# A change to a kernel

A Trainium2 kernel in Tile. Each change is traced through the code before it is run; then its result is given, and at the end why.

## The inputs

From the reference program:

~~~python
D_MODEL = 1024
BATCH = 1
SEQ = 2048
DEPTH = 1
HG_HEADS = 8
HG_DK = 128
HG_DV = D_MODEL // HG_HEADS
HG_CHUNK = 64
RET_HEADS = 8
RET_DV = D_MODEL // RET_HEADS
RET_DK = RET_DV // 2
RET_CHUNK = 128
ROPE_BASE = 10000.0
EPS = 1e-6
HG_Q = HG_HEADS * HG_DK
HG_V = HG_HEADS * HG_DV
RET_Q = RET_HEADS * RET_DK
RET_V = RET_HEADS * RET_DV
SPLITS = [HG_Q, HG_Q, HG_V, HG_V, RET_Q, RET_Q, RET_V, RET_V, D_MODEL, D_MODEL]
D_IN = sum(SPLITS)
kernel_name = "hybrid_hgrn2_retention_gated_block"
_drawn_inputs = setup_inputs
def setup_inputs(seed: int = 0) -> dict:
    key = jax.random.key(seed)
    ks = jax.random.split(key, 12)
    f32 = jnp.float32
    x = jax.random.normal(ks[0], (BATCH, SEQ, D_MODEL), f32)
    c = jax.random.normal(ks[1], (BATCH, D_MODEL), f32)
    norm_g = 1.0 + 0.05 * jax.random.normal(ks[2], (DEPTH, D_MODEL), f32)
    w_ada = 0.5 * D_MODEL ** -0.5 * jax.random.normal(ks[3], (DEPTH, D_MODEL, 3 * D_MODEL), f32)
    b_ada = 0.02 * jax.random.normal(ks[4], (DEPTH, 3 * D_MODEL), f32)
    w_in = D_MODEL ** -0.5 * jax.random.normal(ks[5], (DEPTH, D_MODEL, D_IN), f32)
    hg_lb_logits = 0.5 * jax.random.normal(ks[6], (DEPTH + 1, HG_Q), f32)
    hg_norm_g = 1.0 + 0.05 * jax.random.normal(ks[7], (DEPTH, HG_V), f32)
    ret_norm_g = 1.0 + 0.05 * jax.random.normal(ks[8], (DEPTH, RET_V), f32)
    w_out = D_MODEL ** -0.5 * jax.random.normal(ks[9], (DEPTH, D_MODEL, D_MODEL), f32)
    final_g = 1.0 + 0.05 * jax.random.normal(ks[10], (D_MODEL,), f32)
    return {"x": x, "c": c, "norm_g": norm_g, "w_ada": w_ada, "b_ada": b_ada,
            "w_in": w_in, "hg_lb_logits": hg_lb_logits, "hg_norm_g": hg_norm_g,
            "ret_norm_g": ret_norm_g, "w_out": w_out, "final_g": final_g}
def setup_inputs(seed=0):
    import zlib
    import numpy as np
    out = dict(_drawn_inputs(seed))
    spreads = {}
    factors = {'norm_g': 4.096, 'b_ada': 3.833, 'hg_lb_logits': 8.0, 'hg_norm_g': 8.0, 'ret_norm_g': 8.0}
    for name, (base, spread) in spreads.items():
        noise = np.random.default_rng([zlib.crc32(name.encode()), seed]).standard_normal(out[name].shape)
        drawn = base * np.exp(spread * noise) if base else spread * noise
        out[name] = __import__('jax').numpy.asarray(drawn.astype(out[name].dtype))
    for name, factor in factors.items():
        out[name] = (out[name] * factor).astype(out[name].dtype)
    return out
~~~

## The kernel

This version passes the check below. Parts that the changes do not touch are left out, as marked.

~~~python
from contextlib import ExitStack, contextmanager
from itertools import chain
import concourse.bass as bass
import concourse.tile as tile
from concourse import mybir
from concourse.masks import make_identity
from concourse._compat import with_exitstack
F32 = mybir.dt.float32
F32R = mybir.dt.float32r
I32 = mybir.dt.int32
U8 = mybir.dt.uint8
AF = mybir.ActivationFunctionType
ALU = mybir.AluOpType
AX = mybir.AxisListType
PSUM = bass.MemoryType.PSUM
DRAM = bass.MemoryType.DRAM
EPS = 1e-6
D = 1024
L = 2048
P = 128
KT = D // P
H = 8
NP = H // 2
SB = 1024
NSB = L // SB
BLK = 512
NBLK = SB // BLK
CH = SB // P
NA = 28
# ... lines 30 to 57 stand in the diff
    nc = tc.nc
    V, S, G = nc.vector, nc.scalar, nc.gpsimd
    class InOrder:
        def matmul(self, **kw):
            return tc.keep_in_program_order(nc.tensor.matmul(**kw))
        def transpose(self, **kw):
            return tc.keep_in_program_order(nc.tensor.transpose(**kw))
    PE = InOrder()
    cpool = ctx.enter_context(tc.tile_pool(name="cpool", bufs=1))
    apool = ctx.enter_context(tc.tile_pool(name="apool", bufs=1))
    wpool = ctx.enter_context(tc.tile_pool(name="wpool", bufs=1))
    upool = ctx.enter_context(tc.tile_pool(name="upool", bufs=1))
    dpool = ctx.enter_context(tc.tile_pool(name="dpool", bufs=1, space=DRAM))
    pp = ctx.enter_context(tc.tile_pool(name="pp", bufs=1, space=PSUM))
    small = {"o": 2, "lv": 1, "x0": 1, "x1": 1, "v": 1}
    def bank(name, tag):
        return pp.tile([P, 512], F32, name=name, tag=tag, bufs=small[tag])
    def tmp(name, cols=512):
        return upool.tile([P, cols], F32, name=name, tag="tp", bufs=NTP)
    def dram(name, shape):
        return dpool.tile(shape, F32, name=name, tag=name)
    def const(name, shape, src, dt=F32):
# ... lines 80 to 83 left out
    def const_(name, shape, src, dt=F32):
# ... lines 85 to 87 left out
    NC = 4 * NBLK
# ... lines 89 to 96 left out
        G.tensor_copy(out=dmsk, in_=m32[:, 64:66].unsqueeze(1).broadcast_to([P, NC, 2]))
        for t, src in lates:
            nc.sync.dma_start(out=t, in_=src)
        V.tensor_scalar(out=epsx, in0=epsx, scalar1=float(P), scalar2=None, op0=ALU.mult)
        V.tensor_scalar(out=gnt, in0=gnt, scalar1=float(P) ** 0.5, scalar2=None, op0=ALU.mult)
    ident = cpool.tile([P, P], F32, name="ident", tag="ident")
# ... lines 103 to 108 left out
    xrows = []
    xwhere = [("f", 1)] + [("k", 2)] * 2 + [("q", 2)] * 2 + [("A", NA)] * 3
    for t in range(8):
        tag, bufs = xwhere[t]
        n = {"f": 2 * 513, "k": 1025, "q": 1024, "A": 1024}[tag]
        pool = apool if tag == "A" else upool
        xrows.append(pool.tile([P, n], F32, name=f"xrow{t}", tag=tag, bufs=bufs)[:, 0:1024])
# ... lines 116 to 118 left out
        load_rows(t)
    ng = const("ng", [P, KT], a["ng_t"])
    bad = const("bad", [P, 2 * KT], a["bada_t"])
# ... lines 122 to 127 stand in the diff
    V.tensor_scalar(out=bad[:, KT : 2 * KT], in0=bad[:, KT : 2 * KT], scalar1=1.0, scalar2=None, op0=ALU.add)
    def lower_bounds():
        lbt = tmp("lbt", 4 * H)
        V.tensor_tensor(out=lbt[:, 0:H], in0=lg[:, 0:H], in1=lg[:, H : 2 * H], op=ALU.max)
        V.tensor_tensor(out=lbt[:, H : 2 * H], in0=lg[:, 0:H], in1=lbt[:, 0:H], op=ALU.subtract)
        V.tensor_tensor(out=lbt[:, 2 * H : 3 * H], in0=lg[:, H : 2 * H], in1=lbt[:, 0:H], op=ALU.subtract)
        S.activation(out=lbt[:, H : 3 * H], in_=lbt[:, H : 3 * H], func=AF.Exp)
        V.tensor_tensor(out=lbt[:, 3 * H : 4 * H], in0=lbt[:, H : 2 * H], in1=lbt[:, 2 * H : 3 * H], op=ALU.add)
# ... lines 136 to 141 stand in the diff
            G.tensor_scalar(out=ss, in0=ss, scalar1=n * EPS, scalar2=None, op0=ALU.add)
        else:
            G.tensor_tensor(out=ss, in0=ss, in1=eps, op=ALU.add)
        G.tensor_tensor(out=dst, in0=ss, in1=mhalf.broadcast_to([P, w]), op=ALU.pow)
    epsx = const_("epsx", [P, H], a["epsx"])
# ... lines 147 to 156 stand in the diff
            self.lanes = []
            self.side = []
            self.late = []
# ... lines 160 to 180 left out
        def post(self, wait, fn):
            self.posts.append((self.now + wait, fn))
        def deliver(self, all_=False):
            some = False
            for x in list(self.posts):
                if all_ or x[0] <= self.now:
                    self.posts.remove(x)
                    x[1]()
                    some = True
            return some
# ... lines 191 to 221 left out
    bg = Background()
    held = {}
    def take(tag, cap):
        n = 0
        while held.get(tag, 0) >= cap:
            bg.force()
            n += 1
            if n > 400:
                raise RuntimeError(f"no {tag} is freed")
        if n:
            print("forced", tag, n)
        held[tag] = held.get(tag, 0) + 1
    def give(tag, n=1):
        held[tag] -= n
    combos = {}
    CNAMES = ("A11", "A12", "A22", "S1", "S3", "S2", "S4")
    def halves(t):
        return t[:, 0, :], t[:, 1, :]
    def a_tile(name):
        return halves(apool.tile([P, 2, 512], F32R, name=name, tag="A", bufs=NA))
    def split_into(t, src):
# ... lines 243 to 251 stand in the diff
        use("S3", h21)
        V.tensor_tensor(out=h11, in0=h22, in1=h11, op=ALU.subtract)
        use("S2", h11)
        V.tensor_tensor(out=h12, in0=h12, in1=h11, op=ALU.add)
        use("S4", h12)
    def resident(sb, j):
        def use(nm, src):
# ... lines 259 to 264 stand in the diff
        made = []
        for i in range(2):
            w = apool.tile([P, 1024], F32, name=f"wa{kt}_{i}", tag="A", bufs=NA)
# ... lines 268 to 270 left out
    def row_of_c():
        scb = apool.tile([P, 1024], F32, name="scb", tag="A", bufs=NA)
# ... lines 273 to 284 left out
    def ada(kt, ws, scb):
        m = mods[:, 2 * kt : 2 * kt + 2]
        for i in range(2):
            w = ws[i]
            V.tensor_tensor_reduce(
                out=w, in0=w, in1=scb, scale=1.0, scalar=bad[:, i * KT + kt : i * KT + kt + 1], op0=ALU.mult, op1=ALU.add,
                accum_out=m[:, i : i + 1],
            )
        V.scalar_tensor_tensor(
            out=m[:, 1:2], in0=m[:, 1:2], scalar=float(D) ** 0.5, in1=ng[:, kt : kt + 1], op0=ALU.mult, op1=ALU.mult
        )
        modp[kt], amul[kt] = m[:, 0:1], m[:, 1:2]
    def wsrc(q, b):
        kind, n = QUADS[q][1:]
        k, side = 2 * (b // 2), b % 2
        src, col = {
            "a": (lambda: a["w_a"][n // 2], 2 * (n % 2) + side),
            "v": (lambda: a["w_c"][n // 2], n % 2 + 2 * side),
            "b": (lambda: a["w_b"][n], side),
            "A": (lambda: a["w_d"][n], 2 * side),
            "B": (lambda: a["w_d"][n], 1 + 2 * side),
        }[kind]
# ... lines 307 to 313 stand in the diff
            self.parts = {}
# ... lines 315 to 330 stand in the diff
                nc.scalar.dma_start(out=as_src(t), in_=wsrc(q, {11: 0, 12: 2}.get(b, b)))
                self.nload += 1
        def have(self, q, b):
            while (q, b) not in self.raw:
                if not self.free:
                    raise RuntimeError(f"no weight tile for {QUADS[q]} {b}")
                self.load(0)
            return self.raw[q, b]
        def drop(self, q, b):
            del self.raw[q, b]
            self.free += 1
        def add(self, out, x, y):
            V.tensor_tensor(out=out, in0=x, in1=y, op=ALU.add)
        def split(self, t):
# ... lines 345 to 360 stand in the diff
                    y = [z.rearrange("p (k two h d) -> p two k h d", k=4, h=2, two=2) for z in t]
                    for two in range(2):
                        split_into([z[:, two] for z in y], x[:, two])
# ... lines 364 to 378 stand in the diff
        def pump(self, upto):
            while self.nsplit < min(upto, len(seq)):
                m, q = seq[self.nsplit]
                self.split(halves(wpool.tile([P, 2, 512], F32R, name=f"b{m}_{q}", tag="bw", bufs=NBW)))
    PRIO = 400
    W = Weights()
    ACOMBO = {1: "A11", 2: "A12", 3: "S4", 4: "A22", 5: "S1", 6: "S2", 7: "S3"}
    xb, yb, vb = {}, {}, {}
    def product_step(ps, m, q, j, first, last):
        sb = QUADS[q][0]
        at = combos[sb, ACOMBO[m], j]
        bt = W.parts[m, q]
        at_j = j % 2 * 2 + j // 2
        ls = [z[:, at_j * P : (at_j + 1) * P] for z in bt]
        for n, (x, y) in enumerate(((0, 0), (0, 1), (1, 0))):
            PE.matmul(
                out=ps, lhsT=ls[x], rhs=at[y], start=first and n == 0, stop=last and n == 2,
                skip_group_check=True,
            )
# ... lines 398 to 400 left out
        t = upool.tile([P, 512], F32, name=nm, tag="cc", bufs=NCC)
        S.activation(out=t, in_=ps, func=AF.Copy)
# ... lines 403 to 429 left out
    def xtag(q):
        return f"x{q % 2}"
# ... lines 432 to 449 left out
    hdone, rdone, vsent, rsent, usent, gsent, hfin = {}, {}, {}, {}, {}, {}, {}
    us = {}
    vd = {(h, sb): dram(f"vd{h}_{sb}", [SB, P]) for h in range(H) for sb in range(NSB)}
# ... lines 453 to 464 stand in the diff
            take_a(sb, n, ch, tb, z)
        elif kind == "v":
            take_v(sb, n, ch, tb, z)
        elif kind == "b":
            take_b(sb, n, ch, tb, z)
        else:
            take_g(sb, n, "AB".index(kind), ch, tb, z)
    def take_a(sb, h, ch, tb, z):
# ... lines 473 to 480 left out
            fkq[h, sb] = (f, k, q)
        f, k, q = fkq[h, sb]
# ... lines 483 to 493 stand in the diff
        if (ch, tb) == (0, 1):
            bg.lanes.append(tree(h, sb, f, k, q))
            bg.lanes.append(hgrn_out(h, sb))
    def take_v(sb, h, s, tb, z):
        y = tmp(f"vt{s}_{h}_{sb}_{tb}")
        V.transpose(out=y, in_=z)
        dst = (vdr[h // 2, sb][h % 2] if s else vd[h, sb])[tb * BLK : (tb + 1) * BLK, :]
        def store():
            for i in range(4):
                nc.sync.dma_start(
                    out=dst[:, 32 * i : 32 * i + 32].rearrange("(b a) j -> a b j", a=32),
# ... lines 505 to 511 stand in the diff
    def tables():
        for i, nm in enumerate(("cos", "sin")):
            x, y = tmp(f"tab{i}"), tmp(f"tabt{i}")
# ... lines 515 to 526 left out
    def load_rot(q, tb):
        b = QUADS[q][0] * NBLK + tb
        ct, sn = tmp(f"ct{q}_{tb}"), tmp(f"sn{q}_{tb}")
        sl = slice(b * BLK, (b + 1) * BLK)
        nc.sync.dma_start(out=ct, in_=lin[0, :, sl].unsqueeze(0).broadcast_to([4, 32, BLK]))
        for two in range(2):
            nc.sync.dma_start(
                out=sn[64 * two : 64 * two + 64, :], in_=lin[1 + two, :, sl].unsqueeze(0).broadcast_to([2, 32, BLK])
            )
        rots[tb] = ct, sn
    def take_b(sb, p, s, tb, z):
        b = sb * NBLK + tb
        nm = f"{s}_{p}_{b}"
        ct, sn = rots[tb]
        sw = tmp(f"sw{nm}")
        r = tmp(f"ro{nm}") if (s, tb) == (0, 1) else z
        V.tensor_tensor(out=sw[64:128, :], in0=z[0:64, :], in1=sn[0:64, :], op=ALU.mult)
# ... lines 544 to 566 stand in the diff
        n = 0
        while usent.get((s, h, b), bg.now) > bg.now - 5.0:
            bg.force()
            n += 1
            if n > 400:
# ... lines 572 to 582 stand in the diff
        nm = f"{s}_{h}_{b}"
        if ch == 0:
            sg = tmp(f"sz{nm}")
# ... lines 586 to 593 left out
        else:
            S.activation(out=z, in_=z, func=AF.Sigmoid)
            if tb == 1:
                gpart[1] = z
# ... lines 598 to 606 stand in the diff
        else:
            m = half.pop((h, b))
            V.tensor_tensor(out=m, in0=m, in1=u, op=ALU.add)
# ... lines 610 to 616 stand in the diff
        NU = NBLK
        f0 = upool.tile([P, NU], F32, name=f"f0{nm}", tag="f0", bufs=2)
        V.tensor_copy(out=f0, in_=f[:, :, 0])
        kk = k[:, 0 : NU * 512]
# ... lines 621 to 623 left out
        V.tensor_tensor(out=qk0, in0=q16[:, :, 0], in1=k16[:, :, 0], op=ALU.mult)
# ... lines 625 to 629 left out
        for li in range(7):
# ... lines 631 to 698 left out
            if m == 8:
                for r0 in range(0, P, 32):
# ... lines 701 to 731 stand in the diff
        for i in range(n):
            S.activation(out=junk, in_=pos[i], func=AF.Square, accum_out=ss[:, i : i + 1])
# ... lines 734 to 746 stand in the diff
            nc.sync.dma_start(out=st, in_=std[h])
# ... lines 748 to 776 stand in the diff
                while True:
                    ahead(n)
                    if n in age and bg.now >= age[n] + 6.0:
# ... lines 780 to 782 left out
                po = bank(f"poh{h}_{gc}", "o")
                sl = slice(n * P, (n + 1) * P)
# ... lines 785 to 790 left out
                if gc == 0:
                    V.tensor_copy(out=st, in_=po[:, P : 2 * P])
                elif not last:
# ... lines 794 to 802 stand in the diff
                        hfin[h, sb] = True
                        hnext[0] = (h + 1) % H
# ... lines 805 to 809 left out
    hnext = [0]
    rnext = [(0, 0)]
    def retention(p, sb):
        h0 = 2 * p
        g0 = sb * CH
        while rnext[0] != (sb, p):
            yield True
        rs = upool.tile([P, P], F32, name=f"rs{p}_{sb}", tag="rs", bufs=1)
        if sb:
            nc.sync.dma_start(out=rs, in_=rstd_d[p])
        qks, kzs, vrs, scms, age, u = {}, {}, {}, {}, {}, {}
        rows = [slice(64 * j, 64 * j + 64) for j in range(2)]
        dT = upool.tile([P, 256], F32, name=f"dT{p}_{sb}", tag="dT", bufs=1)
        nc.sync.dma_start(out=dT, in_=a["dT"][:, h0 * P : (h0 + 2) * P])
        def fetch(n):
            g = g0 + n
            qks[n] = upool.tile([P, 2, P], F32, name=f"rqk{p}_{g}", tag="rqk", bufs=NQP)
            sl = slice(n * P, (n + 1) * P)
            nc.sync.dma_start(out=qks[n], in_=rd[p, sb][:, :, sl].rearrange("s p t -> p s t"))
# ... lines 829 to 838 stand in the diff
            while nf < CH and nf <= n + 1:
                b = sb * NBLK + nf // 4
# ... lines 841 to 843 left out
                fetch(nf)
                nf += 1
# ... lines 846 to 856 stand in the diff
            last = g == L // P - 1
# ... lines 858 to 863 stand in the diff
                vb_ = [vrs[m][:, j, :] for j in range(2)]
                po = bank(f"por{p}_{g}", "o")
                pos = [po[:, 0:P], pt[:, 1, P : 2 * P]]
# ... lines 867 to 871 left out
                if not last:
                    for j, r in enumerate(rows):
                        PE.matmul(out=x[r, :], lhsT=kzs[m][:, r], rhs=vb_[j], start=True, stop=True)
# ... lines 875 to 880 stand in the diff
                        out=rs, in0=rs, scalar=gC[:, p : p + 1], in1=x, op0=ALU.mult, op1=ALU.add
                    )
# ... lines 883 to 885 left out
                for j in range(2):
                    PE.matmul(
# ... lines 888 to 900 stand in the diff
                        nc.sync.dma_start(out=rstd_d[p], in_=rs)
            n += 1
# ... lines 903 to 905 left out
        for tb in range(NBLK):
            b = sb * NBLK + tb
            rb = upool.tile([P, 512], F32, name=f"rb{b}", tag="mu", bufs=4)
            for t in range(4):
                ss = upool.tile([P, 2], F32, name=f"xss{b}_{t}", tag="ss", bufs=4)
# ... lines 911 to 950 left out
    def change_h(sb):
        for nm in ("A12", "S1", "A11", "S4", "S2", "S3", "A22"):
            for j in range(4):
# ... lines 954 to 956 left out
                split_into(t, x)
                yield
# ... lines 959 to 973 stand in the diff
        def turned(tb, kt):
            ps = bank(f"xps{tb}_{kt}", ("lv", "v")[tb])
            for n in range(4):
# ... lines 977 to 1031 stand in the diff
        for kt in range(KT):
            w = tmp(f"wg{j}_{kt}")
            nc.sync.dma_start(out=w, in_=a["w_gate"][j, kt])
# ... lines 1035 to 1042 left out
        for _ in range(2):
            yield
        ps = bank(f"gps{j}", "lv")
        PE.matmul(out=ps, lhsT=ones, rhs=acc, start=True, stop=True)
        V.tensor_tensor(out=acc, in0=ps, in1=bgt, op=ALU.add)
        nc.sync.dma_start(out=gated[j], in_=acc)
    def load_wo():
        for nh in range(2):
            gate[nh] = upool.tile([P, 512], F32, name=f"gate{nh}", tag="mu", bufs=4)
            nc.sync.dma_start(out=gate[nh], in_=gated[nh])
            for kt in range(KT):
                w = tmp(f"wr{kt}_{nh}")
                nc.sync.dma_start(out=w, in_=a["w_o"][kt // 2, nh][:, kt % 2, :])
                t = wod[kt, nh] = a_tile(f"wo{kt}_{nh}")
                V.tensor_tensor(out=w, in0=w, in1=gate[nh], op=ALU.mult)
# ... lines 1058 to 1070 left out
    def out_half(t, nh):
        if nh == 0:
            xts[t] = apool.tile([P, 1024], F32, name=f"xo{t}", tag="A", bufs=NA)
            nc.sync.dma_start(out=xts[t], in_=a["x"][t * P : (t + 1) * P, :])
            sss[t] = upool.tile([P, 2], F32, name=f"oss{t}", tag="ss", bufs=4)
        xh = [xts[t][:, i * 512 : (i + 1) * 512] for i in range(2)]
        ss = sss[t]
        fg = pro["fg"]
        ps = bank(f"ops{t}_{nh}", ("x0", "x1", "v")[pro["n"] % 3])
        pro["n"] += 1
        for kt in range(KT):
# ... lines 1082 to 1088 left out
        V.tensor_tensor(out=xh[nh], in0=xh[nh], in1=ps, op=ALU.add)
# ... lines 1090 to 1099 left out
        V.tensor_tensor(out=r[:, 0:1], in0=ss[:, 1:2], in1=ss[:, 0:1], op=ALU.add)
        rstd_of(r[:, 0:1], r[:, 0:1], D)
        S.activation(out=xh[0], in_=xh[0], func=AF.Copy, scale=r[:, 0:1])
        V.scalar_tensor_tensor(
            out=xh[1], in0=xh[1], scalar=r[:, 0:1], in1=fg[:, 512:1024], op0=ALU.mult, op1=ALU.mult
        )
# ... lines 1106 to 1123 stand in the diff
            bg.side.append(chain(ada_row(0), ada_row(1)))
        if (m, q) == (1, mid):
            pro["h"] = change_h(1)
        if (m, q - mid) in NEXT:
            some(pro["h"], NEXT[m, q - mid])
        if q == NQ - 1:
# ... lines 1130 to 1133 left out
            if m == 4:
                pro["fg"] = apool.tile([P, 1024], F32, name="fg", tag="A", bufs=NA)
                nc.sync.dma_start(out=pro["fg"], in_=a["fg"].broadcast_to([P, 1024]))
                V.tensor_scalar(
                    out=pro["fg"], in0=pro["fg"], scalar1=float(D) ** 0.5, scalar2=None, op0=ALU.mult
# ... lines 1139 to 1148 stand in the diff
    nm = 1
    for t, nh in order:
        while nm < min(t + 3, L // P):
            if nm == CH:
                bg.drain()
# ... lines 1154 to 1156 left out
    bg.drain()
# ... lines 1158 to 1171 left out
    epsx = (EPS / xi**2).T
    zeta = (np.exp(lg[:, None] * (P - 1.0 - idx)) * 0.125).T
# ... lines 1174 to 1240 left out
~~~

## The check

Each version is built for the chip and then run in the instruction-level simulator with its race detector on. The run must end, and the outputs must be finite and agree with the reference within bounds. A version can fail by a data race, a semaphore race, a deadlock, NaN or inf, wrong values, a read of memory that it has not written, or a refusal by the build. The simulator fills memory that was never written with NaN and refuses most reads of bytes that still belong to an earlier tile. Tile gives a tile its slot at its first write; tiles of one tag take their slots in the order in which the code first writes them, while other ready work may be reordered; a deadlock over slots is found when the kernel is built.

## Change 1, to the kernel above

~~~diff
--- before.py
+++ after.py
@@ -30,28 +30,21 @@
 NBW = 3
 NR = 5
 NCC = 5
-NTP = 5
+NTP = 4
 NQP = 3
-NVH = 3
-GAP = 7.0
-FIRST = 3
+NVH = 2
+GAP = 8.0
+FIRST = 2
 ORDER = """a0 v0 b0 v1 a1 b1 v2 a2 A0 B0 v3 a3 A1 B1 v4 b2 a4 A2 B2 v5 a5 A3 B3 v6 b3 a6 A4 B4 v7 a7 A5 B5 B6 A6 B7 A7"""
 def all_quads():
     return [(sb, x[0], int(x[1])) for sb in range(NSB) for x in ORDER.split()]
 QUADS = all_quads()
 NQ = len(QUADS)
 def product_order():
-    made = [(5, 0), (3, 0)]
-    for i in range(NQ):
-        nxt = i + 1
-        if i + 1 < FIRST:
-            made += [(6, i), (5, nxt), (7, i), (3, nxt), (4, i)]
-        elif i < FIRST:
-            made += [(6, i), (2, nxt), (7, i), (5, nxt), (4, i)]
-        elif i + 1 < NQ:
-            made += [(1, i), (3, i), (6, i), (2, nxt), (7, i), (5, nxt), (4, i)]
-        else:
-            made += [(1, i), (3, i), (6, i), (7, i), (4, i)]
+    made = [(5, 1), (3, 1), (6, 1)]
+    for i in range(1, NQ):
+        n = i + 1
+        made += [(2, n), (7, i), (1, n), (5, n), (4, i), (3, n), (6, n)] if n < NQ else [(7, i), (4, i)]
     return made
 @with_exitstack
 def tile_hybrid(ctx: ExitStack, tc: tile.TileContext, a: dict, out: bass.AP):
@@ -122,6 +115,7 @@
     lg = const("lg", [P, 2 * H], a["lb_t"])
     lb = cpool.tile([P, H], F32, name="lb", tag="lb")
     omlb = cpool.tile([P, H], F32, name="omlb", tag="omlb")
+    nomlb = cpool.tile([P, H], F32, name="nomlb", tag="nomlb")
     sc = cpool.tile([P, KT], F32, name="sc", tag="sc")
     S.activation(out=sc, in_=cT, func=AF.Sigmoid)
     V.tensor_tensor(out=sc, in0=sc, in1=cT, op=ALU.mult)
@@ -136,6 +130,7 @@
         V.reciprocal(lbt[:, 3 * H : 4 * H], lbt[:, 3 * H : 4 * H])
         V.tensor_tensor(out=lb, in0=lbt[:, H : 2 * H], in1=lbt[:, 3 * H : 4 * H], op=ALU.mult)
         V.tensor_scalar(out=omlb, in0=lb, scalar1=-1.0, scalar2=1.0, op0=ALU.mult, op1=ALU.add)
+        V.tensor_scalar(out=nomlb, in0=lb, scalar1=1.0, scalar2=-1.0, op0=ALU.mult, op1=ALU.add)
     def rstd_of(dst, ss, n, eps=None):
         w = ss.shape[-1]
         if eps is None:
@@ -147,10 +142,9 @@
     gC = const_("gC", [P, NP], a["gC"])
     zeta = const_("zeta", [P, H], a["zeta"])
     gnt = const_("gnt", [P, 2 * H], a["gn"].rearrange("s n (j e) -> e (s n j)", j=2))
-    af = cpool.tile([P, NC, P], F32, name="af", tag="af")
-    G.memset(af, 0.0)
     ad = cpool.tile([P, NC, 32], F32, name="ad", tag="ad")
     G.memset(ad, 0.0)
+    junk = cpool.tile([P, P], mybir.dt.bfloat16, name="junk", tag="junk")
     mT_dram = [dram(f"mT{sb}_{b}", [H, P, BLK]) for sb in range(NSB) for b in range(NBLK)]
     class Background:
         def __init__(self):
@@ -243,9 +237,8 @@
         S.activation(out=t[0], in_=src, func=AF.Copy)
         return V.tensor_tensor(out=t[1], in0=src, in1=t[0], op=ALU.subtract)
     def combine(h11, h12, h21, h22, use):
-        use("A11", h11)
-        use("A12", h12)
-        use("A22", h22)
+        for nm, t in (("A11", h11), ("A12", h12), ("A22", h22)):
+            use(nm, t)
         V.tensor_tensor(out=h22, in0=h21, in1=h22, op=ALU.subtract)
         use("S1", h22)
         V.tensor_tensor(out=h21, in0=h11, in1=h21, op=ALU.subtract)
@@ -259,6 +252,9 @@
             t = combos[sb, nm, j] = a_tile(f"{nm}_{sb}_{j}")
             split_into(t, src)
         return use
+    def sums_of(sb, j):
+        use = resident(sb, j)
+        return lambda nm, src: use(nm, src) if nm[0] == "S" else None
     modp, amul = {}, {}
     mods = cpool.tile([P, 2 * KT], F32, name="mods", tag="mods")
     def ada_load(kt):
@@ -307,7 +303,7 @@
         return src()[k : k + 2, :, :, col * P : (col + 1) * P].rearrange("k p i c -> p i k c")
     def as_src(t):
         return t.rearrange("p (i k c) -> p i k c", k=2, i=2)
-    seq = [(m, q) for q in range(FIRST) for m in (1, 2)] + product_order()
+    seq = [(1, 1), (2, 1)] + product_order()
     class Weights:
         def __init__(self):
             self.raw = {}
@@ -315,16 +311,16 @@
             self.nload = 0
             self.nsplit = 0
             self.free = NR
-            self.order = [(q, m + 10) for q in range(FIRST) for m in (1, 2)]
+            self.order = [(1, 11), (1, 12)]
             for m, q in seq:
-                want = {2: (2,), 5: (0, 1), 3: (3,)}.get(m, ())
+                want = {2: (2,), 1: (0,), 5: (1,), 3: (3,)}.get(m, ())
                 if q < FIRST:
                     want = {5: (0, 1), 3: (3,), 6: (2,)}.get(m, ())
                 self.order += [(q, b) for b in want]
         def tile(self, nm):
             self.free -= 1
             return wpool.tile([P, 512], F32, name=nm, tag="r", bufs=NR)
-        def load(self, reserve=1):
+        def load(self, reserve=0):
             while self.nload < len(self.order) and self.free > reserve:
                 q, b = self.order[self.nload]
                 t = self.raw[q, b] = self.tile(f"w{q}_{b}")
@@ -345,16 +341,12 @@
             m, q = seq[self.nsplit]
             have = self.have
             with tc.high_priority(offset=PRIO):
+                first = q < FIRST
                 if m == 5:
-                    b11, b12 = have(q, 0), have(q, 1)
-                    if not self.free:
-                        raise RuntimeError("no tile for a sum of weights")
-                    z = self.raw[q, 5] = self.tile(f"wz{q}")
-                    self.add(z, b11, b12)
+                    self.add(have(q, 0), have(q, 0), have(q, 1))
                 elif m == 6:
-                    self.add(have(q, 5), have(q, 5), have(q, 3))
-                first = q < FIRST
-                b = {1: 11 if first else 0, 2: 12 if first else 2, 3: 3, 4: 2, 5: 5, 6: 5, 7: 1}[m]
+                    self.add(have(q, 0), have(q, 0), have(q, 3))
+                b = {1: 11 if first else 0, 2: 12 if first else 2, 3: 3, 4: 2, 5: 0, 6: 0, 7: 1}[m]
                 src = have(q, b)
                 if QUADS[q][1] == "b":
                     x = src.rearrange("p (k h two d) -> p two k h d", k=4, h=2, two=2)
@@ -364,15 +356,13 @@
                 else:
                     split_into(t, src)
                 if m == 6:
-                    self.add(have(q, 2), have(q, 2), have(q, 5))
+                    self.add(have(q, 2), have(q, 2), have(q, 0))
                     self.add(have(q, 1), have(q, 1), have(q, 3))
             if m == 6:
-                self.drop(q, 5)
+                self.drop(q, 0)
                 self.drop(q, 3)
-            if m in (1, 7, 4) or first and m == 2:
+            if m in (7, 4) or first and m < 3:
                 self.drop(q, b)
-            if m == 5 and first:
-                self.drop(q, 0)
             self.parts[m, q] = t
             self.nsplit += 1
             self.load()
@@ -453,12 +443,13 @@
     vdr = {(p, sb): dram(f"vdr{p}_{sb}", [2, SB, P]) for p in range(NP) for sb in range(NSB)}
     ud = {(s, h, b): dram(f"ud{s}_{h}_{b}", [P, 512]) for s in range(2) for h in range(H) for b in range(2 * NSB)}
     rd = {(p, sb): dram(f"rd{p}_{sb}", [2, P, SB]) for p in range(NP) for sb in range(NSB)}
-    kzd = {(p, sb): dram(f"kzd{p}_{sb}", [SB, P]) for p in range(NP) for sb in range(NSB)}
     std = [dram(f"std{h}", [P, P]) for h in range(H)]
     rstd_d = [dram(f"rsd{p}", [P, P]) for p in range(NP)]
     gated = dram("gated", [2, P, 512])
     fkq = {}
+    seq_q = [0]
     def deliver(q, ch, tb, z):
+        seq_q[0] = q
         sb, kind, n = QUADS[q]
         b = sb * NBLK + tb
         if kind == "a":
@@ -483,11 +474,12 @@
         sg = tmp(f"sg{h}_{sb}_{ch}_{tb}")
         S.activation(out=sg, in_=z, func=AF.Sigmoid)
         if ch == 0:
-            V.tensor_scalar(
-                out=f[:, tb, 0:512], in0=sg, scalar1=omlb[:, h : h + 1], scalar2=lb[:, h : h + 1], op0=ALU.mult, op1=ALU.add
+            S.activation(
+                out=f[:, tb, 0:512], in_=sg, func=AF.Identity, scale=omlb[:, h : h + 1], bias=lb[:, h : h + 1]
             )
-            V.tensor_scalar(
-                out=k[:, tb * 512 : (tb + 1) * 512], in0=f[:, tb, 0:512], scalar1=-1.0, scalar2=1.0, op0=ALU.mult, op1=ALU.add
+            S.activation(
+                out=k[:, tb * 512 : (tb + 1) * 512], in_=sg, func=AF.Identity, scale=nomlb[:, h : h + 1],
+                bias=omlb[:, h : h + 1],
             )
         else:
             V.tensor_tensor(out=q[:, tb * 512 : (tb + 1) * 512], in0=z, in1=sg, op=ALU.mult)
@@ -505,7 +497,7 @@
                     in_=y[32 * i : 32 * i + 32, :].rearrange("a (b j) -> a b j", j=32),
                 )
             vsent[s, h, sb * NBLK + tb] = bg.now
-        bg.post(3.0, store)
+        bg.post(5.0, store)
         if (s, tb) == (0, 1) and h % 2:
             bg.lanes.insert(0, retention(h // 2, sb))
     lin = dram("lin", [3, 32, L])
@@ -544,23 +536,13 @@
         V.tensor_tensor(out=sw[0:64, :], in0=z[64:128, :], in1=sn[64:128, :], op=ALU.mult)
         V.tensor_tensor(out=r, in0=z, in1=ct, op=ALU.mult)
         V.tensor_tensor(out=r, in0=r, in1=sw, op=ALU.add)
-        if s == 1:
-            V.transpose(out=sw, in_=r)
         def store():
             dst = rd[p, sb][s].rearrange("(h two d) t -> two h d t", two=2, d=32)[:, :, :, tb * BLK : (tb + 1) * BLK]
             for two in range(2):
                 nc.sync.dma_start(out=dst[two], in_=r[64 * two : 64 * two + 64, :])
-            if s == 1:
-                kz = kzd[p, sb][tb * BLK : (tb + 1) * BLK, :]
-                for i in range(4):
-                    c0 = (i % 2) * 64 + (i // 2) * 32
-                    nc.sync.dma_start(
-                        out=kz[:, c0 : c0 + 32].rearrange("(b a) j -> a b j", a=32),
-                        in_=sw[32 * i : 32 * i + 32, :].rearrange("a (b j) -> a b j", j=32),
-                    )
             rsent[s, p, b] = bg.now
-        bg.post(4.0, store)
-    gpart, mus, half = {}, {}, {}
+        bg.post(6.0, store)
+    gpart, mus, uts, half, waits = {}, {}, {}, {}, {}
     def fetch_u(q, tb):
         sb, kind, h = QUADS[q]
         s, b = "AB".index(kind), sb * NBLK + tb
@@ -572,11 +554,13 @@
                 raise RuntimeError(f"no u {s} {h} {b}")
         if n:
             print("forced u", s, h, b, n)
-        ut = mus[s, tb] = upool.tile([P, 512], F32, name=f"mu{s}_{h}_{b}", tag="mu", bufs=4)
-        for i in range(4):
-            nc.sync.dma_start(
-                out=ut[32 * i : 32 * i + 32, :].rearrange("e (c j t) -> e c j t", c=4, j=4),
-                in_=ud[s, h, b].rearrange("(j e) (c i t) -> i e c j t", j=4, c=4, i=4)[i],
+        ut = mus[h, s, tb] = upool.tile([P, 512], F32, name=f"mu{s}_{h}_{b}", tag="mu", bufs=4)
+        nc.sync.dma_start(out=ut, in_=ud[s, h, b])
+    def turned_u(h, s, tb, tag):
+        ps = uts[h, s, tb] = bank(f"uT{h}_{s}_{tb}", tag)
+        for c in range(4):
+            PE.transpose(
+                out=ps[:, c * P : (c + 1) * P], in_=mus[h, s, tb][:, c * P : (c + 1) * P], identity=ident
             )
     def take_g(sb, h, s, ch, tb, z):
         b = sb * NBLK + tb
@@ -598,9 +582,15 @@
                 return
             g = gpart.pop(0)
             V.tensor_tensor(out=g, in0=g, in1=z, op=ALU.mult)
-        u = mus.pop((s, tb))
+        if tb == 0:
+            meet(sb, h, s, tb, g)
+        else:
+            waits[0] = (xtag(seq_q[0]), h, s, tb, lambda: meet(sb, h, s, tb, g))
+    def meet(sb, h, s, tb, g):
+        b = sb * NBLK + tb
+        u = mus.pop((h, s, tb))
         V.scalar_tensor_tensor(
-            out=u, in0=g, scalar=gnt[:, s * H + h : s * H + h + 1], in1=u, op0=ALU.mult, op1=ALU.mult
+            out=u, in0=g, scalar=gnt[:, s * H + h : s * H + h + 1], in1=uts.pop((h, s, tb)), op0=ALU.mult, op1=ALU.mult
         )
         if (h, b) not in half:
             half[h, b] = u
@@ -610,7 +600,7 @@
             def store():
                 nc.sync.dma_start(out=mT_dram[b][h], in_=m)
                 msent[h, b] = bg.now
-            bg.post(3.0, store)
+            bg.post(8.0, store)
     msent = {}
     def tree(h, sb, f, k, q):
         nm = f"{h}_{sb}"
@@ -701,31 +691,17 @@
                     S.activation(out=af[r0 : r0 + 32, :, r0 : r0 + 32], in_=ad[r0 : r0 + 32], func=AF.Copy)
         tl = upool.tile([P, NC], F32, name=f"tl{nm}", tag="tl", bufs=2)
         V.tensor_copy(out=tl.rearrange("p (j c) -> p j c", j=NU), in_=f[:, :, 0:4])
-        ff = f.rearrange("p j t -> p (j t)")[:, 0 : NU * 512]
-        placed = kk.rearrange("p (c d) -> p c d", c=NC)
-        age = {}
+        give("f")
+        yield
         for bb in range(NBLK):
-            V.transpose(out=ff[:, bb * 512 : (bb + 1) * 512], in_=kk[:, bb * 512 : (bb + 1) * 512])
-            dk = dpool.tile([P, 512], F32, name=f"dk{nm}_{bb}", tag="dk", bufs=2 * NBLK)
-            def fetch(bb=bb, dk=dk):
-                for j in range(4):
-                    nc.sync.dma_start(
-                        out=placed[32 * j : 32 * j + 32, 4 * bb : 4 * bb + 4, :].rearrange("r c (i t) -> r c i t", i=4),
-                        in_=dk.rearrange("(i r) (c j t) -> j r c i t", i=4, c=4, j=4)[j],
-                    )
-                age[bb] = bg.now
-            def store(bb=bb, dk=dk, fetch=fetch):
-                nc.sync.dma_start(out=dk, in_=ff[:, bb * 512 : (bb + 1) * 512])
-                if bb == NBLK - 1:
-                    give("f")
-                bg.post(4.0, fetch)
-            bg.post(4.0 + 2.0 * bb, store)
-        for bb in range(NBLK):
-            while bb not in age or bg.now < age[bb] + 9.0:
-                yield True
-            us[h, sb * NBLK + bb] = (q, kk, tl, f0)
-            yield True
-    def normed(pos, dsts, nm, junk, eps=None):
+            yield
+            ps = bank(f"kT{nm}_{bb}", "lv")
+            ks = kk[:, bb * 512 : (bb + 1) * 512]
+            for c in range(4):
+                PE.transpose(out=ps[:, c * P : (c + 1) * P], in_=ks[:, c * P : (c + 1) * P], identity=ident)
+            S.activation(out=ks, in_=ps, func=AF.Copy)
+            us[h, sb * NBLK + bb] = (q, kk, tl, f0, bg.now)
+    def normed(pos, dsts, nm, eps=None):
         n = len(pos)
         ss = upool.tile([P, 2], F32, name=f"ss{nm}", tag="ss", bufs=4)
         rr = upool.tile([P, 2], F32, name=f"rr{nm}", tag="rr", bufs=4)
@@ -734,13 +710,12 @@
         rstd_of(rr[:, 0:n], ss[:, 0:n], P, eps)
         for i in range(n):
             S.activation(out=dsts[i], in_=pos[i], func=AF.Copy, scale=rr[:, i : i + 1])
-    def turn_u(s, h, b, u):
-        y = tmp(f"ut{s}_{h}_{b}")
-        V.transpose(out=y, in_=u.rearrange("p c e -> p (c e)"))
+    def send_u(s, h, b, c, u):
         def store():
-            nc.sync.dma_start(out=ud[s, h, b], in_=y)
-            usent[s, h, b] = bg.now
-        bg.post(3.0, store)
+            nc.sync.dma_start(out=ud[s, h, b][:, (c - 1) * P : (c + 1) * P], in_=u.rearrange("p c e -> p (c e)"))
+            if c == 3:
+                usent[s, h, b] = bg.now
+        bg.post(5.0, store)
     def hgrn_out(h, sb):
         st = upool.tile([P, P], F32, name=f"st{h}_{sb}", tag="st", bufs=2)
         if sb:
@@ -748,29 +723,34 @@
         vs, age = {}, {}
         def fetch(n):
             b = sb * NBLK + n // 4
-            vs[n] = upool.tile([P, P], F32, name=f"vh{h}_{sb}_{n}", tag="vh", bufs=NVH)
-            nc.sync.dma_start(out=vs[n], in_=vd[h, sb][n * P : (n + 1) * P, :])
-            age[n] = bg.now
+            t = upool.tile([P, 2, P], F32, name=f"vh{h}_{sb}_{n}", tag="vh", bufs=NVH)
+            nc.sync.dma_start(out=t, in_=vd[h, sb][n * P : (n + 2) * P, :].rearrange("(c t) e -> t c e", t=P))
+            for c in range(2):
+                vs[n + c] = t[:, c, :]
+                age[n + c] = bg.now
         nf = 0
         def ahead(n):
             nonlocal nf
-            while nf < CH and nf <= n + 1:
+            while nf < CH and nf <= n + 2:
                 t = vsent.get((0, h, sb * NBLK + nf // 4))
-                if t is None or t > bg.now - 5.0:
+                if t is None or t > bg.now - 6.0:
                     return
                 fetch(nf)
-                nf += 1
+                nf += 2
         for bb in range(NBLK):
             b = sb * NBLK + bb
-            while (h, b) not in us:
+            while (h, b) not in us or (bb == 0 and h != hnext[0]):
                 if bb == 0 and h == hnext[0]:
                     ahead(0)
                 yield True
-            q, ktok, tl, f0 = us[h, b]
+            q, ktok, tl, f0, made = us[h, b]
+            while bg.now < made + 5.0:
+                yield True
             if b:
                 V.tensor_scalar(out=st, in0=st, scalar1=f0[:, bb : bb + 1], scalar2=None, op0=ALU.mult)
-            u = upool.tile([P, 4, P], F32, name=f"uh{h}_{b}", tag="uh", bufs=1)
             for cc in range(4):
+                if cc % 2 == 0:
+                    u = upool.tile([P, 2, P], F32, name=f"uh{h}_{b}_{cc}", tag="uh", bufs=2)
                 n = 4 * bb + cc
                 gc = 4 * b + cc
                 last = gc == L // P - 1
@@ -794,9 +774,10 @@
                     V.scalar_tensor_tensor(
                         out=st, in0=st, scalar=tl[:, n : n + 1], in1=po[:, P : 2 * P], op0=ALU.mult, op1=ALU.add
                     )
-                normed([o], [u[:, cc, :]], f"h{h}_{gc}", po[:, 2 * P : 3 * P])
+                normed([o], [u[:, cc % 2, :]], f"h{h}_{gc}")
+                if cc % 2:
+                    send_u(0, h, b, cc, u)
                 if cc == 3:
-                    turn_u(0, h, b, u)
                     if bb == NBLK - 1:
                         give("q")
                         give("k")
@@ -829,10 +810,8 @@
             age[n] = bg.now
         def fetch_v(n):
             g = g0 + n
-            kzs[n] = upool.tile([P, P], F32, name=f"rkz{p}_{g}", tag="rkz", bufs=2)
             vrs[n] = upool.tile([P, 2, P], F32, name=f"vr{p}_{g}", tag="vr", bufs=2)
             sl = slice(n * P, (n + 1) * P)
-            nc.sync.dma_start(out=kzs[n], in_=kzd[p, sb][sl, :])
             nc.sync.dma_start(out=vrs[n], in_=vdr[p, sb][:, sl, :].rearrange("j t e -> t j e"))
         n = nf = 0
         while n <= CH:
@@ -846,11 +825,6 @@
             if n < CH and (n not in age or bg.now < age[n] + 6.0):
                 yield True
                 continue
-            if n:
-                for j, r in enumerate(rows):
-                    S.activation(
-                        out=kzs[n - 1][:, r], in_=kzs[n - 1][:, r], func=AF.Copy, scale=zeta[:, h0 + j : h0 + j + 1]
-                    )
             if n < CH:
                 fetch_v(n)
             m, g = n - 1, g0 + n - 1
@@ -858,6 +832,8 @@
             pt = pp.tile([P, 2, 512], F32, name=f"rt{p}_{g0 + n}", tag="rt", bufs=1)
             x = pt[:, 0, P : 2 * P]
             if n < CH:
+                kz = pt[:, 1, 2 * P : 3 * P]
+                PE.transpose(out=kz, in_=qks[n][:, 1, :], identity=ident)
                 for j, r in enumerate(rows):
                     PE.matmul(out=pt[:, j, 0:P], lhsT=qks[n][r, 1, :], rhs=qks[n][r, 0, :], start=True, stop=True)
             if n:
@@ -875,6 +851,9 @@
             if n < CH:
                 scms[n] = upool.tile([P, 2, P], F32, name=f"scm{p}_{g0 + n}", tag="scm", bufs=2)
                 V.tensor_tensor(out=scms[n], in0=pt[:, :, 0:P], in1=dT.rearrange("p (j t) -> p j t", j=2), op=ALU.mult)
+                kzs[n] = upool.tile([P, P], F32, name=f"rkz{p}_{g0 + n}", tag="rkz", bufs=2)
+                for j, r in enumerate(rows):
+                    S.activation(out=kzs[n][:, r], in_=kz[:, r], func=AF.Copy, scale=zeta[:, h0 + j : h0 + j + 1])
             if n:
                 if g and not last:
                     V.scalar_tensor_tensor(
@@ -888,13 +867,13 @@
                         out=pos[j], lhsT=scms[m][:, j], rhs=vb_[j], start=g == 0, stop=True, skip_group_check=True
                     )
                 b = g // 4
-                if m % 4 == 0:
+                if m % 2 == 0:
                     for j in range(2):
-                        u[j] = upool.tile([P, 4, P], F32, name=f"ur{h0 + j}_{b}", tag="ur", bufs=2)
-                normed(pos, [u[j][:, m % 4, :] for j in range(2)], f"r{p}_{g}", po[:, 2 * P : 3 * P], epsx[:, h0 : h0 + 2])
-                if m % 4 == 3:
+                        u[j] = upool.tile([P, 2, P], F32, name=f"ur{h0 + j}_{g}", tag="ur", bufs=4)
+                normed(pos, [u[j][:, m % 2, :] for j in range(2)], f"r{p}_{g}", epsx[:, h0 : h0 + 2])
+                if m % 2:
                     for j in range(2):
-                        turn_u(1, h0 + j, b, u[j])
+                        send_u(1, h0 + j, b, m % 4, u[j])
                 if m == CH - 1:
                     rnext[0] = (sb, p + 1) if p + 1 < NP else (sb + 1, 0)
                     if not last:
@@ -959,15 +938,14 @@
     def opening():
         was = {0: ada_load(0)}
         scb = row_of_c()
-        W.load()
         was[4] = ada_load(4)
         for t in range(4, 8):
             load_rows(t)
-        rs = {}
+        sqj = upool.tile([P, 1024], mybir.dt.bfloat16, name="sqj", tag="tp", bufs=NTP)
+        raws = {}
         def stats(t):
             ss = upool.tile([P, 2], F32, name=f"x0ss{t}", tag="ss", bufs=4)
-            sq = pp.tile([P, 2, 512], F32, name=f"x0sq{t}", tag="rt", bufs=1)
-            S.activation(out=sq.rearrange("p a b -> p (a b)"), in_=xrows[t], func=AF.Square, accum_out=ss[:, 0:1])
+            S.activation(out=sqj, in_=xrows[t], func=AF.Square, accum_out=ss[:, 0:1])
             r = upool.tile([P, 2], F32, name=f"x0r{t}", tag="rr", bufs=4)
             rstd_of(r[:, 0:1], ss[:, 0:1], D)
             S.activation(out=xrows[t], in_=xrows[t], func=AF.Copy, scale=r[:, 0:1])
@@ -977,55 +955,105 @@
                 PE.transpose(
                     out=ps[:, n * P : (n + 1) * P], in_=xrows[4 * tb + n][:, kt * P : (kt + 1) * P], identity=ident
                 )
-            x = tmp(f"h0_{tb}_{kt}")
+            if tb:
+                x = tmp(f"h0_{tb}_{kt}")
+            elif kt == 3:
+                x = upool.tile([P, 512], F32, name="h0_3", tag="cc", bufs=NCC)
+            elif kt == 7:
+                x = tmp("h0_7")
+            else:
+                if kt < 4:
+                    raws[kt] = apool.tile([P, 2, 512], F32, name=f"h0_{kt}", tag="A", bufs=NA)
+                x = raws[kt % 4][:, kt // 4, :]
             S.activation(out=x, in_=ps, func=AF.Identity, scale=amul[kt], bias=modp[kt])
             return x
+        def split_a(tb, kt, x):
+            if kt < 4 and tb:
+                t = [upool.tile([P, 512], F32R, name=f"A21_{kt}_{i}", tag="mu", bufs=4) for i in range(2)]
+                split_into(t, x)
+                return t
+            nm = "A22" if tb else ("A11", "A12")[kt // 4]
+            t = combos[0, nm, kt % 4] = a_tile(f"{nm}_0_{kt % 4}")
+            split_into(t, x)
+            return t
+        hs, ats = {}, {}
+        KO = [0, 4, 1, 5, 2, 6, 3, 7]
+        def prepare(tb, s):
+            kt = KO[s]
+            if tb == 0:
+                ada(kt, was.pop(kt), scb)
+            hs[tb, kt] = turned(tb, kt)
+            ats[tb, kt] = split_a(tb, kt, hs[tb, kt])
+        def plain_step(ps, b, at, kt):
+            j = kt % 4
+            at_j = j % 2 * 2 + j // 2
+            ls = [z[:, at_j * P : (at_j + 1) * P] for z in plain[b]]
+            for n, (x, y) in enumerate(((0, 0), (0, 1), (1, 0))):
+                PE.matmul(
+                    out=ps, lhsT=ls[x], rhs=at[y], start=kt == KO[0] and n == 0, stop=kt == KO[-1] and n == 2,
+                    skip_group_check=True,
+                )
+        def part_tile(nm, tag, bufs):
+            return [upool.tile([P, 512], F32R, name=f"{nm}_{x}", tag=tag, bufs=bufs) for x in range(2)]
         for t in range(4):
             stats(t)
-        hs = {}
-        KO = [0, 4, 1, 5, 2, 6, 3, 7]
-        for i in range(2 * FIRST):
-            m, q = seq[i]
-            if i < NBW:
-                t = halves(wpool.tile([P, 2, 512], F32R, name=f"b{m}_{q}", tag="bw", bufs=NBW))
+        plain = {}
+        def plain_split(b):
+            w = W.tile(f"wp{b}")
+            nc.scalar.dma_start(out=as_src(w), in_=wsrc(0, b))
+            if b < 3:
+                t = halves(wpool.tile([P, 2, 512], F32R, name=f"bp{b}", tag="bw", bufs=NBW))
             else:
-                tag, bufs = ("cc", NCC) if i < NBW + 2 else ("ur", 2)
-                t = [upool.tile([P, 512], F32R, name=f"b{m}_{q}_{x}", tag=tag, bufs=bufs) for x in range(2)]
-            W.split(t)
-        for s, kt in enumerate(KO):
+                t = part_tile("bp3", "cc", NCC)
+            split_into(t, w)
+            W.free += 1
+            plain[b] = t
+        for b in (0, 1):
+            plain_split(b)
+        prepare(0, 0)
+        for b in (2, 3):
+            plain_split(b)
+        W.load()
+        W.split(part_tile("b1_1", "cc", NCC))
+        W.split(halves(upool.tile([P, 2, 512], F32R, name="b2_1", tag="af", bufs=1)))
+        two = pp.tile([P, 2, 512], F32, name="c01_y1", tag="rt", bufs=1)
+        acc = {(0, 0): bank("c00", "o"), (1, 0): bank("c10", "o"), (1, 1): bank("c11", "x0"), (0, 1): two[:, 0, :]}
+        xb[1], yb[1] = bank("x1", "x1"), two[:, 1, :]
+        for s in range(KT + 2):
+            if s < 2:
+                for t in (4 + 2 * s, 5 + 2 * s):
+                    stats(t)
             if s + 2 < KT:
                 was[KO[s + 2]] = ada_load(KO[s + 2])
-            ada(kt, was.pop(kt), scb)
-            hs[0, kt] = turned(0, kt)
-            if s == 1:
-                for t in range(4, 8):
-                    stats(t)
-                hs[1, 0] = turned(1, 0)
-            if s:
-                hs[1, kt] = turned(1, kt)
-            if s % 2:
-                j = s // 2
-                combine(hs.pop((0, j)), hs.pop((0, 4 + j)), hs.pop((1, j)), hs.pop((1, 4 + j)), resident(0, j))
-                if s == 1:
-                    two = pp.tile([P, 2, 512], F32, name="xy2", tag="rt", bufs=1)
-                    xb[0], yb[0] = bank("x0", "x0"), bank("y0", "o")
-                    xb[1], yb[1] = bank("x1", "x1"), bank("y1", "o")
-                    xb[2], yb[2] = two[:, 0, :], two[:, 1, :]
-                for q in range(FIRST):
-                    product_step(xb[q], 1, q, j, j == 0, j == 3)
-                    product_step(yb[q], 2, q, j, j == 0, j == 3)
-        for q in range(FIRST):
-            W.parts.pop((1, q))
-            W.parts.pop((2, q))
+            if s + 1 < KT:
+                prepare(0, s + 1)
+            if 0 <= s - 1 < KT:
+                prepare(1, s - 1)
+            if s < KT:
+                kt = KO[s]
+                for ch in range(2):
+                    plain_step(acc[ch, 0], 2 * (kt // 4) + ch, ats[0, kt], kt)
+                m, j = 1 + kt // 4, kt % 4
+                product_step(yb[1] if m == 2 else xb[1], m, 1, j, j == 0, j == 3)
+            if s >= 2:
+                kt = KO[s - 2]
+                for ch in range(2):
+                    plain_step(acc[ch, 1], 2 * (kt // 4) + ch, ats[1, kt], kt)
+                if kt >= 4:
+                    j = kt - 4
+                    combine(hs.pop((0, j)), hs.pop((0, 4 + j)), hs.pop((1, j)), hs.pop((1, 4 + j)), sums_of(0, j))
+        for m in (1, 2):
+            W.parts.pop((m, 1))
+        after(2, 1)
         lower_bounds()
+        for ch, tb in ((0, 0), (1, 0), (1, 1), (0, 1)):
+            deliver(0, ch, tb, acc[ch, tb])
+        after(1, 1)
         late_consts()
         tables()
-        load_rot(2, 0)
-        for q in range(FIRST):
-            after(2, q)
-            if q == 0:
-                after(1, q)
     opening()
+    af = upool.tile([P, NC, P], F32, name="af", tag="af", bufs=1)
+    G.memset(af, 0.0)
     gate, wod, mts, xts, sss, pro = {}, {}, {}, {}, {}, {}
     def ada_row(j):
         acc = upool.tile([P, 512], F32, name=f"acc{j}", tag="mu", bufs=4)
@@ -1106,18 +1134,28 @@
         for i in range(2):
             nc.sync.dma_start(out=out[t * P : (t + 1) * P, i * 512 : (i + 1) * 512], in_=xh[i])
         del mts[t], xts[t]
+    def meet_last():
+        tag, h, s, tb, fn = waits.pop(0)
+        turned_u(h, s, tb, tag)
+        fn()
     def some(gen, n):
         for _ in range(n):
             next(gen, None)
     NEXT = {(1, 0): 4, (3, 0): 4, (6, 0): 4, (2, 1): 4, (7, 0): 4, (4, 0): 4, (1, 1): 4}
     mid = max(i for i, q in enumerate(QUADS) if q[0] == 0)
-    for i in range(2 * FIRST, len(seq)):
+    for i in range(2, len(seq)):
         m, q = seq[i]
         kind = QUADS[q][1]
+        if m == 6 and 0 in waits:
+            meet_last()
+        if kind in "AB" and m == 6:
+            turned_u(QUADS[q][2], "AB".index(kind), 0, "v")
         if kind in "AB" and m in (2, 1):
             fetch_u(q, 2 - m)
-        if kind == "b" and m in (1, 6) and q >= FIRST:
-            load_rot(q, m // 6)
+        if kind == "b" and m == 2:
+            load_rot(q, 0)
+        if m == 2 and QUADS[q - 1][1] == "b":
+            load_rot(q - 1, 1)
         if QUADS[q] == (0, "a", 5) and m == 1:
             bg.side.append(next_h(1))
         if QUADS[q] == (1, "a", 5) and m == 1:
@@ -1139,10 +1177,7 @@
                 )
                 out_m(0)
         product(i)
-        if q < FIRST and m == 5 and q:
-            after(1, q)
-        if (m, q) == (6, 2):
-            load_rot(2, 1)
+    meet_last()
     pro["n"] = 0
     T0 = 2
     order = [(t, nh) for nh in range(2) for t in range(T0)] + [(t, nh) for t in range(T0, L // P) for nh in range(2)]
~~~

### Trace

1. The hunks in order.
- Constants: NTP 5→4, NVH 3→2, GAP 8, FIRST 3→2, and a new `product_order`.
- New constant `nomlb` [P,8].
- `af` leaves cpool; bf16 `junk` [P,128] is added.
- `combine` is looped; `sums_of` is a filter.
- `seq`, `Weights.order`, `load`, `split` and `drop` change (tags r, bw).
- `kzd` is dropped; `seq_q` is added.
- `take_a` moves to ScalarE. Store delays grow to 5, 6 and 8.
- `fetch_u`, `turned_u`, `meet` and `waits` (mu, v, x0/x1).
- `tree` turns k on TensorE in bank `lv`. `normed` writes `junk`. `send_u` stores pairs of chunks.
- `hgrn_out` uses paired vh tiles. Retention turns k into `rt`, columns 2P:3P of half 1.
- `opening` is rewritten, with quad 0 done as eight plain products. `af` then goes into upool tag `af`.
- Main loop: `meet_last`, `load_rot` times, start index 2.

2. Weight ring, NR=5. `order` begins (1,11),(1,12),(1,0),(1,1),(1,3),(1,2),(2,2),(2,0),(2,1),(2,3). In `opening` each plain weight does `self.free -= 1` and then `W.free += 1`, so `W.load()` takes five. Split (1,1) drops 11 and loads (1,2); split (2,1) drops 12 and loads (2,2). Split (6,1) drops 0 and 3 and loads (2,0),(2,1). (7,1) drops 1 and loads (2,3); (4,1) drops 2 and loads (3,2). At (6,2) two more come free. No `have` meets an empty ring. In place, tile 0 becomes b0+b1 at m=5. In the new order (1,n) precedes (5,n), so m=1 still reads the plain b0. (2,n) precedes (6,n), which alters tile 2. Closed.

3. Does the plain product index the right blocks? `2 * (kt // 4) + ch` against `wsrc`'s `k = 2 * (b // 2), b % 2` gives rows by kt half and columns by ch. `at_j` is the mapping of `product_step`. Start falls at kt=0 and stop at kt=7, the ends of KO. For quad 1, `m = 1 + kt // 4` uses A11 and A12, with j running 0 to 3. Correct.

4. PSUM in `opening`: c00 and c10 take o's two slots, c11 takes x0, X takes x1, `two` takes the two rt banks, and `turned` takes lv and v. That is eight banks, one open group per bank. The skill's PSUM page says a start clears written bits over the whole bank, and no two of these groups share one.

5. Slots in `opening`.
- cc: bp3 (2), b1_1 (2), h0_3 (1) = 5 = NCC.
- bw: bp0 to bp2 = 3.
- mu: A21 pairs at s=1,3,5,7, each used one trip later, at most 4.
- tp: `sqj` ends at s=1. At s=7 the live ones are (1,2), (1,6), h0_7 and (1,3) = 4; combine j=2 then frees two before (1,7) at s=8. Fits.
- A at s=7: A11/A12 8, A22 3, sums 8, xrows 3, raws[2] 1 = 23, plus 4 new sums = 27. At s=8 the raw is gone and A22_3 arrives: 27. At s=9 the xrows are gone: 24+4 = 28 = NA.
Closed.

6. Are raw halves changed before they are split? `combine` at s runs on KO[s-2], whose tb=1 tiles were split at s-1. A11, A12, A22 and A21 are all split from `hs` before the in-place subtractions. `sums_of` drops only the A names, already present in `combos`. Quad 1 and later never need A21.

7. `af`: `b2_1` is 2·512·4 = 4096 bytes and `af` is 8·128·4 = 4096, same tag, bufs=1. The last read of b2_1 is at s=7, and `G.memset(af, 0.0)` is written after `opening()`. The tree lane, appended by deliver(0,0,1), first writes `af` at m == 8. Whether `after(1, 1)` advances lanes is left out, but a tree reaching level 8 there is not indicated.

8. Quad 0 hands PSUM banks to `take_a`. ScalarE reads z, and `V.tensor_tensor(out=q..., in0=z, in1=sg)` has one PSUM operand. `lower_bounds()` precedes it and writes `nomlb` = lb−1. k = sg·(lb−1)+(1−lb) = 1−f. Correct.

9. `tree`: f0 and tl are copied before `give("f")`, and f is not read afterwards. Each 128-column chunk of kk turns [d,t] to [t,d] in `lv`, then is copied back over ks; Tile orders the write after the transposes' read. `us` carries five fields and is unpacked as five.

10. vh pairs: n=0 fetches 0 and 2 (nf=4). n=1 has 4>3, so none. n=2 fetches 4 into the slot of chunks 0,1, both already used. n=6: nf=8, stop. `h != hnext[0]` keeps another head from taking these slots early.

11. `send_u`: c=1 writes columns 0:2P, c=3 writes 2P:4P and sets `usent`. The third uh tile may be coded before the first's posted store. That store depends only on earlier writes, so it can be issued and free the slot. `fetch_u` reads [t,(c e)], and the four transposes give [e,t]. Layout agrees with z.

12. Retention: rd rows are (h two d), so the transpose has columns 64j+32two+d, as the old c0 formula gave. kz is written before the matmul with start=True in the same bank. That start clears bits and not data, by the skill's PSUM page. zeta is applied on the copy out. kzs[n] is allocated after kzs[m] is read, 2 slots.

13. mu and x tags: a deferred `meet` of quad i runs before (6,i+1). The next use of x{i%2} as a product bank is (2,i+2), later. mu at (1,B6): A5 tb1, B5 tb1 and B6's two make 4; tiles A5 tb0 and B5 tb0 end by a meet after (6,B5) and a store, independent of `waits`. The turn for tb=0 takes `v` before product (6,q). When the V sum leaves that bank is in lines left out, so this stays a residual risk.

14. `change_h` with the new order. S3 is replaced before (1,mid+1), after (7,mid). A22 is now replaced before (4,mid), which still reads A22_0. Does this corrupt or lock? The keys carry sb, and the new tile waits for the slot of an old one. (4,mid) needs none of the new tiles, and tp tiles of earlier deliveries come first. It is a delay, not a cycle. (3,mid+1) follows S4, replaced earlier.

15. tp at b quads: ct, sn, sw, r = 4 slots at (0,1), with tb0's pair already released. `load_rot(q-1, 1)` at (2,q) precedes (7,q-1). `load_rot(2, 0)` at (2,2) follows `tables()`.

16. Space: tp −2048, vh +512, junk +256, nomlb +32; uh, ur and rkz are equal and `af` moves at equal size. It shrinks. `junk` is bf16 but the accumulator output goes to fp32 `ss`.

17. No fault follows from the printed lines. The riskiest new access is the A22 replacement ahead of (4,mid), closed by `at = combos[sb, ACOMBO[m], j]` with its sb key and by slot release after the last reader. The remaining doubt is a slot cycle over `v`, tp or the last quad's weight loading. The forecast is a pass, with deadlock as the likeliest failure.

Verdict before the run: it passes the check (chance of passing: 72 in 100).

### Result

The version deadlocked.

~~~text
DeadlockException: Deadlock detected!
Tile gate0_20082 (needed by I-20083, InstDMACopy from kernel.py::1080) is waiting for a slot of tag 'mu' of pool 'upool' (bufs=4); all of that tag's slots are held by mu0_7_2_20041, mu0_7_3_20080, mu1_7_2_19884, mu1_7_3_19923.
Tile sz0_7_2_20125 (needed by I-20126, InstActivation from kernel.py::570) is waiting for a slot of tag 'tp' of pool 'upool' (bufs=4); all of that tag's slots are held by wr0_0_20084, wr1_0_20090, wr2_0_20096, wr3_0_20102.
Tile uT7_1_1_20209 (needed by I-20210, InstMatmult from kernel.py::57) is waiting for a slot of tag 'x0' of pool 'pp' (bufs=1); all of that tag's slots are held by x70_19925.
If the tiles on a line above must be live at the same time, raise bufs= for their tag or give some of them another tag.
  line 1272, in kernel: with _tile.TileContext(nc) as tc:
~~~

## Trying a fix

`gate0` wants a fifth `mu` slot. Quad 70 (B7) left `mu1_7_2`, `mu1_7_3` for `half`; quad 71 (A7) fetched `mu0_7_2`, `mu0_7_3`. A slot returns only after A7's first `meet`, after (6,71). `wr0_0` to `wr3_0` fill `tp`, each waiting for `gate0`; `sz0_7_2`, which that `meet` needs, waits behind them. `uT7_1_1` waits for `x70`, likely read by B7's last delivery, whose `sz` tile also queues for `tp`. `NTP = 4` removed the spare slot. The gates need a home outside `mu`. Tag `af` fits exactly: 4096 bytes, and `fetch_u(71, 1)` has already waited for the last `usent`, so every use of `af` is coded.

~~~diff
--- before.py
+++ after.py
@@ -1076,6 +1076,7 @@
         nc.sync.dma_start(out=gated[j], in_=acc)
     def load_wo():
+        gates = upool.tile([P, 2, 512], F32, name="gates", tag="af", bufs=1)
         for nh in range(2):
-            gate[nh] = upool.tile([P, 512], F32, name=f"gate{nh}", tag="mu", bufs=4)
+            gate[nh] = gates[:, nh, :]
             nc.sync.dma_start(out=gate[nh], in_=gated[nh])
             for kt in range(KT):
~~~

The gates then wait only for the last reader of `af`, which precedes them in the code, so the four `wr` tiles finish and `tp` passes to the `sz` tiles. The space total is unchanged. The `wo` tiles need slots of `A`: four come free after (2,71), four more after each of (1,71), (5,71) and (3,71). The left-out pace of `load_wo` and a fault hidden later in the tail remain the risks; a pass is more likely. Chance of passing: 75 in 100.

The patched version passed the check.

The pass confirms that the gates' claim on `mu` closed the cycle: the patch cures it for the check and adds no order beyond the wait for the last reader of `af`; no chip ran it. "left `mu1_7_2`, `mu1_7_3` for `half`": the second still awaited B7's deferred `meet`. The reader of `x70` and the pace of `load_wo` were guesses at left-out lines.

## Why change 1 failed

The deciding rule stands under the check: a tile takes its slot at its first write, in code order within its tag, so `sz0_7_2` gets a `tp` slot only when one of the earlier `wr` tiles, which wait on `gate0`, is released. The gates were in `mu` before the change too. Likely the fifth `tp` slot protected them; this was not run separately.

On a chip. The build stops while the instructions are being ordered, so no program exists and nothing reaches a chip.

The trace in hindsight. Step 13 was incomplete. It counted `mu` at B6 ("make 4") and stopped, never taking the final pair B7, A7 together with the other users of the tag. The printed line `gate[nh] = upool.tile([P, 512], F32, name=f"gate{nh}", tag="mu", bufs=4)` adds a fifth claimant.

Step 15 counted `tp` only at the b quads. It missed that `load_wo` draws `tmp(f"wr{kt}_{nh}")` tiles that wait on the gate, just as NTP falls from 5 to 4. No step visited `load_wo`. Its call is not printed, but its printed tiles share both tags, which was reason enough to count them at the last quad.

Step 17 named `tp` and the last quad's weight loading as a doubt but traced no cycle. Its statement that no fault follows from the printed lines went too far while that count was missing.

To carry over. When a change lowers a tag's `bufs`, reorders products or defers a consumer, count every user of each shared tag at the last trip too, epilogue prefetches included. Check whether a tile waiting in one tag gates the release of tiles that hold another.
